# A change to a kernel

A Trainium2 kernel in raw Bass. Each change is traced through the code before it is run; then its result is given, and at the end why.

## The inputs

From the reference program:

~~~python
D_MODEL = 1024
BATCH = 1
SEQ = 1024
DEPTH = 1
GRID_W = 64
HEAD_DIM = 64
D_MIX = D_MODEL
A_HEADS = 8
A_KV_HEADS = 2
B_HEADS = 8
A_WIDTH = A_HEADS * HEAD_DIM
A_KV_WIDTH = A_KV_HEADS * HEAD_DIM
B_WIDTH = B_HEADS * HEAD_DIM
SPLITS = (A_WIDTH, A_KV_WIDTH, A_KV_WIDTH, A_WIDTH, B_WIDTH, B_WIDTH, B_WIDTH, B_WIDTH)
D_IN = sum(SPLITS)
Q_BLOCK = 128
AXIS_DIM = HEAD_DIM // 2
ROPE_PAIRS = AXIS_DIM // 2
ROPE_THETA = 10000.0
NA_KH = 8
NA_KW = 16
NA_COL_BLOCK = 16
NA_BAND = NA_COL_BLOCK + NA_KW
EPS = 1e-6
D_DN = 512
DN_HEADS = 4
DN_HEAD_DIM = 128
CONV_WIDTH = 4
CHUNK = 64
D_ATT = 512
ATT_HEADS = 8
ATT_HEAD_DIM = 64
DILATED_PATTERNS = ((128, 1), (512, 4), (2048, 16))
N_BUCKETS = 32
MAX_DISTANCE = 2048
D_MIX_2 = D_DN + D_ATT
D_IN_2 = 4 * D_DN + 2 * DN_HEADS + 4 * D_ATT
_drawn_inputs = setup_inputs
def setup_inputs(seed=0):
    out = dict(first_inputs(seed))
    for name, value in second_inputs(seed + 1).items():
        if name != "x":
            out[name + "_2"] = value
    return out
def setup_inputs(seed=0):
    import zlib
    import numpy as np
    out = dict(_drawn_inputs(seed))
    spreads = {}
    factors = {'norm_gain': 8.0,
     'q_norm_a': 8.0,
     'k_norm_a': 8.0,
     'na_rpb': 8.0,
     'q_norm_w_2': 8.0,
     'k_norm_w_2': 8.0,
     'rel_bias_2': 3.013}
    for name, (base, spread) in spreads.items():
        noise = np.random.default_rng([zlib.crc32(name.encode()), seed]).standard_normal(out[name].shape)
        drawn = base * np.exp(spread * noise) if base else spread * noise
        out[name] = __import__('jax').numpy.asarray(drawn.astype(out[name].dtype))
    for name, factor in factors.items():
        out[name] = (out[name] * factor).astype(out[name].dtype)
    return out
~~~

## The kernel

This version passes the check below. Parts that the changes do not touch are left out, as marked.

~~~python
from contextlib import ExitStack
import numpy as np
import concourse.bass as bass
from concourse import mybir
F32 = mybir.dt.float32
F32R = mybir.dt.float32r
ACT = mybir.ActivationFunctionType
ALU = mybir.AluOpType
AX = mybir.AxisListType
P = 128
SEQ = 1024
NT = SEQ // P
D = 1024
KT = D // P
HD = 64
EPS = 1e-6
NEG = -1.0e30
A_HEADS, A_KV, B_HEADS = 8, 2, 8
GROUP = A_HEADS // A_KV
D_IN = 3328
QA0, KA0, VA0, GA0, QB0, KB0, VB0, GB0 = 0, 512, 640, 768, 1280, 1792, 2304, 2816
GRID_W, ROWS = 64, 16
NA_KH, NA_KW = 8, 16
RIDX = 2 * NA_KH - 1
CIDX = 2 * NA_KW - 1
NA_LINE = 2 * GRID_W
# ... lines 27 to 30 left out
ATT_HEADS = 8
# ... lines 32 to 35 left out
class Kit:
    def __init__(self, nc, ctx, clears=True, side="left"):
        self.nc, self.ctx, self.owned, self.side = nc, ctx, [], side
        if clears:
            ctx.callback(self.retire)
    def retire(self):
        if self.owned:
            self.nc.clear_and_free_semaphores(self.owned)
            self.nc.all_engine_barrier()
    def sb(self, name, shape, dt=F32):
        return self.ctx.enter_context(self.nc.sbuf_tensor(name, shape, dt, side=self.side))
    def psum(self, name, shape=(P, 8, 512)):
        return self.ctx.enter_context(self.nc.psum_tensor(name, list(shape), F32))
    def sem(self, name):
        self.owned.append(self.nc.alloc_semaphore(name))
        return self.owned[-1]
    def sems(self, name, n):
        return [self.sem(f"{name}{i}") for i in range(n)]
def rows(ap, t, c0=0, c1=None):
    return ap[t * P:(t + 1) * P, c0:c1 if c1 is not None else ap.shape[1]]
class Part:
    def __init__(self, sync, gpsimd, tensor, scalar, vector, s, weights=None):
        self.weights = weights
        self.sync, self.gpsimd, self.tensor, self.scalar, self.vector, self.s = sync, gpsimd, tensor, scalar, vector, s
class Turner:
    def __init__(self, nc, k, tag, h, ident, hT_hi, hT_lo, ps, banks, h_ready):
        self.nc, self.ident, self.ps, self.banks = nc, ident, ps, banks
        self.hT_hi, self.hT_lo, self.h_of, self.h_ready = hT_hi, hT_lo, h, h_ready
        self.half_transposed = k.sem(tag + "half_transposed")
        self.hi_ready = k.sem(tag + "hi_ready")
        self.lo_ready = k.sem(tag + "lo_ready")
    def turn(self, pe, t):
        pe.wait_ge(self.h_ready, t + 1)
        for half in range(2):
# ... lines 70 to 79 left out
        for half in range(2):
# ... lines 81 to 84 left out
        for half in range(2):
# ... lines 86 to 90 left out
class Norm(Turner):
    def __init__(self, nc, k, tag, x_dram, gain_dram, ident, hT_hi, hT_lo, ps, x_ring, h_ring, gain):
        super().__init__(nc, k, tag, lambda t: h_ring[t % 2], ident, hT_hi, hT_lo, ps, (6, 7), k.sem(tag + "h_ready"))
        self.x_dram, self.gain_dram = x_dram, gain_dram
        self.x, self.h, self.gain = x_ring, h_ring, gain
        self.stat = k.sb(tag + "stat", [P, 4, NT])
        self.x_loaded = k.sems(tag + "x_loaded", len(x_ring))
        self.gain_loaded = k.sem(tag + "gain_loaded")
        self.squares_summed = k.sem(tag + "squares_summed")
        self.var_ready = k.sem(tag + "var_ready")
        self.std_ready = k.sem(tag + "std_ready")
        self.rstd_ready = k.sem(tag + "rstd_ready")
# ... lines 103 to 134 left out
class Chunk:
    def __init__(self, col0, width, by, chan=False, dst=None, spill=None, at=0, silu=False, scale=None,
                 before=None, more=0, more_dst=None):
        self.col0, self.width, self.by, self.chan, self.dst = col0, width, by, chan, dst
        self.spill, self.at, self.silu, self.scale = spill, at, silu, scale
        self.before = before
        self.more, self.more_dst = more, more_dst
        self.total = width + more
        self.jobs = 2 * (width // P) if chan else NT
class Projection:
    RING = 3
    LAG = 3
    def __init__(self, nc, k, tag, w_dram, chunks, hT_hi, hT_lo, ps, norm, more=0, banks=(0, 1, 2, 3, 4, 5)):
        self.norm, self.banks = norm, banks
        self.nc, self.w_dram, self.chunks, self.hi, self.lo, self.ps = nc, w_dram, chunks, hT_hi, hT_lo, ps
        self.raw = k.sb(tag + "w_raw", [P, KT, CW + more])
        self.w_hi = k.sb(tag + "w_hi", [P, 2, KT, CW + more], F32R)
        self.gains = k.sb(tag + "gains", [P, 2, HD]) if more else None
        self.w_lo = k.sb(tag + "w_lo", [P, 2, KT, CW + more], F32R)
# ... lines 154 to 159 left out
        self.job_done = k.sem(tag + "job_done")
        self.emptied = {"act": k.sem(tag + "emptied_by_act"), "dve": k.sem(tag + "emptied_by_dve")}
        self.stored = k.sems(tag + "stored", self.RING)
        self.jobs = []
# ... lines 164 to 193 left out
    def sync(self, sp, also=None):
# ... lines 195 to 226 left out
    def gpsimd(self, pool, first=2, end=None):
        for c in range(first, len(self.chunks) if end is None else end):
            self.split_lo(pool, self.nc.gpsimd, c)
    def multiply(self, pe, c, j, between=None):
        ch, n = self.chunks[c], self.number[c, j]
        w_hi, w_lo = self.w_hi[:, c % 2], self.w_lo[:, c % 2]
# ... lines 233 to 261 left out
    def empty(self, eng, by, c, j):
        ch, n = self.chunks[c], self.number[c, j]
        eng.wait_ge(self.job_done, n + 1)
# ... lines 265 to 332 left out
class QueryTurns:
    def __init__(self, nc, g, k, ps, bank):
        self.nc, self.g, self.ps, self.bank = nc, g, ps, bank
        self.units = [(t, h) for t in range(NT) for h in range(A_HEADS)]
        self.hi = k.sb("a_q_hi", [P, 2, 4 * P], F32R)
        self.lo = k.sb("a_q_lo", [P, 2, 4 * P], F32R)
        self.twice = k.sb("a_q_twice", [P, 2, 4, 2, HD])
        self.doubled = k.sem("a_q_doubled")
        self.transposed = k.sem("a_q_transposed")
        self.hi_ready = k.sem("a_q_hi_ready")
        self.lo_ready = k.sem("a_q_lo_ready")
        self.scores_ready = k.sem("a_scores_ready")
    def double(self, pool, grp):
# ... lines 346 to 349 left out
        self.nc.gpsimd.tensor_copy(self.twice[:, grp % 2, :, :, :],
                                   src.unsqueeze(2).to_broadcast([P, 4, 2, HD])).then_inc(self.doubled, 1)
# ... lines 352 to 359 left out
    def high(self, act, grp):
        act.wait_ge(self.transposed, grp + 1)
        if grp >= 2:
            act.wait_ge(self.scores_ready, 4 * (grp - 1))
        self.nc.scalar.copy(self.hi[:, grp % 2, :], self.ps[:, self.bank, :]).then_inc(self.hi_ready, 1)
    def low(self, dve, grp):
        dve.wait_ge(self.hi_ready, grp + 1)
        self.nc.vector.tensor_tensor(self.lo[:, grp % 2, :], self.ps[:, self.bank, :], self.hi[:, grp % 2, :].bitcast(F32),
                                     ALU.subtract).then_inc(self.lo_ready, 1)
def project_1_part(nc, g, k, ps, hT_hi, hT_lo, q_turns):
# ... lines 370 to 383 left out
    pr = Projection(nc, k, "p1_", g.w_in, chunks, hT_hi, hT_lo, ps, norm)
# ... lines 385 to 400 left out
    k_transposed = k.sem("k_transposed")
    kk_ready = k.sem("kk_ready")
    KEYS_AT, QUERIES_AT = 8, 10
    def sync(sp):
# ... lines 405 to 420 left out
        W = 4 * RIDX * NA_LINE
        for i in range(2):
            band = bass.AP(tensor=g.na_lines.tensor, offset=i * GRID_W * W + GRID_W - 1,
                           ap=[[W - 1, GRID_W], [NA_LINE, 4 * RIDX], [1, GRID_W]])
            sp.dma_start(g.na_table[i * GRID_W:(i + 1) * GRID_W, :, :], band).then_inc(na_loaded, 16)
        pr.sync(sp)
    def gpsimd(pool):
        pr.gpsimd(pool, 2, KEYS_AT + 1)
        pool.wait_ge(roped, NT)
        for n in range(2 * A_KV):
            kv, half = n // 2, n % 2
            if n >= 2:
                pool.wait_ge(k_transposed, n - 1)
            src = qkv[:, 4 * half:4 * half + 4, 512 + kv * HD:512 + (kv + 1) * HD]
            nc.gpsimd.tensor_copy(k_twice[:, n % 2, :, :, :],
                                  src.unsqueeze(2).to_broadcast([P, 4, 2, HD])).then_inc(k_doubled, 1)
        pr.gpsimd(pool, KEYS_AT + 1, QUERIES_AT + 1)
        for grp in range(2):
            q_turns.double(pool, grp)
        pr.gpsimd(pool, QUERIES_AT + 1)
    def tensor(pe):
        pe.wait_ge(g.ident_loaded, 32)
        pr.first_tensor(pe)
        for c in range(2, len(chunks)):
# ... lines 445 to 448 left out
            if c == QUERIES_AT:
                pe.wait_ge(kk_ready, 2 * A_KV)
                q_turns.turn(pe, 0)
    def turn_keys(pe, n):
# ... lines 453 to 458 left out
        last.then_inc(k_transposed, 1)
    def scalar(act):
        pr.first_scalar(act)
        for c in range(2, len(chunks)):
            pr.split_hi(act, c + 1)
            pr.empty_chunk(act, "act", c)
            if c == 3:
                act.wait_ge(var_ready, 1)
                nc.scalar.activation(stat[:, 1, :], stat[:, 0, :], ACT.Sqrt).then_inc(std_ready, 1)
    def vector(dve):
# ... lines 469 to 515 left out
        for n in range(2 * A_KV):
            kv, half = n // 2, n % 2
            dve.wait_ge(k_transposed, n + 1)
            both = g.kk[:, kv, half * 512:half * 512 + 512]
            step(nc.vector.tensor_copy(both, ps[:, 6 + n % 2, :]))
            lo = g.kk[HD:P, kv, half * 512:half * 512 + 512]
            nc.vector.tensor_tensor(lo, ps[HD:P, 6 + n % 2, :], lo.bitcast(F32), ALU.subtract).then_inc(kk_ready, 1)
        for c in range(len(chunks)):
            if c == len(chunks) - 1:
                q_turns.low(dve, 0)
            pr.empty_chunk(dve, "dve", c)
# ... lines 527 to 533 stand in the diff
    n_groups = n_units // 4
    q_hi, q_lo = q_turns.hi, q_turns.lo
# ... lines 536 to 543 stand in the diff
    fold_loaded = k.sem("a_fold_loaded")
    v_hi_ready = k.sem("a_v_hi_ready")
    v_lo_ready = k.sem("a_v_lo_ready")
    q_lo_ready, scores_ready = q_turns.lo_ready, q_turns.scores_ready
# ... lines 548 to 551 left out
    pt_lo_ready = k.sem("a_pt_lo_ready")
    values_done = k.sem("a_values_done")
    out_t_ready = k.sem("a_out_t_ready")
    folded = k.sem("a_folded")
# ... lines 556 to 568 stand in the diff
            grp, i = u // 4, u % 4
            pe.wait_ge(q_lo_ready, grp + 1)
            if u >= 2:
                pe.wait_ge(prob_ready, u - 1)
            else:
                pe.wait_ge(pr.emptied["dve"], pr.emptied_before(len(pr.jobs) - 2 * (1 - u), "dve"))
            for half in range(2):
                keys = g.kk[:, h // GROUP, half * 512:half * 512 + 512]
                bank = ps[:, 2 * (u % 2) + half, :]
                nc.tensor.matmul(bank, q_hi[:, grp % 2, i * P:(i + 1) * P], keys, start=True, stop=False)
                last = nc.tensor.matmul(bank, q_lo[:, grp % 2, i * P:(i + 1) * P], keys, start=False, stop=True)
            last.then_inc(scores_ready, 1)
        def turn_probs(u):
            pe.wait_ge(prob_ready, u + 1)
            for half in range(2):
                if u >= 1:
                    pe.wait_ge(pt_lo_ready, 2 * u + half - 1)
                for j in range(4):
                    c = 4 * half + j
                    last = nc.tensor.transpose(ps[:, 4 + half, j * P:(j + 1) * P],
                                               prob(u)[:, c // 2, (c % 2) * P:(c % 2) * P + P], g.ident[:, :])
                last.then_inc(half_transposed, 1)
        def values(grp, tiles):
            kv = units[4 * grp][1] // GROUP
            if tiles[0] == 0:
                pe.wait_ge(pt_lo_ready, 8 * (grp + 1))
                pe.wait_ge(v_lo_ready, kv + 1)
                if grp >= 1:
# ... lines 597 to 607 stand in the diff
            pe.wait_ge(out_t_ready, grp + 1)
            if grp == 0:
                pe.wait_ge(fold_loaded, 16)
# ... lines 611 to 616 left out
        q_turns.turn(pe, 1)
# ... lines 618 to 634 left out
    def vector(dve):
        def split_v(kv):
            v0 = 640 + kv * HD
            src = g.qkv_a[:, :, v0:v0 + HD]
            nc.vector.tensor_copy(v[:, kv, :, 0, :], src).then_inc(v_hi_ready, 1)
            dve.wait_ge(v_hi_ready, kv + 1)
            nc.vector.tensor_tensor(v[:, kv, :, 1, :], src, v[:, kv, :, 0, :].bitcast(F32),
                                    ALU.subtract).then_inc(v_lo_ready, 1)
        def row_max(u):
            dve.wait_ge(scores_ready, u + 1)
            s = ps[:, 2 * (u % 2):2 * (u % 2) + 2, :].rearrange("p b n -> p (b n)")
            nc.vector.tensor_reduce(stat[:, 0, u:u + 1], s, AX.X, ALU.max, negate=True).then_inc(max_ready, 1)
        def probs_low(u, half):
            grp, i = u // 4, u % 4
            dve.wait_ge(pt_hi_ready, 2 * u + half + 1)
            nc.vector.tensor_tensor(part(pt_lo, grp, half, i), ps[:, 4 + half, :].rearrange("p (c q) -> p c q", c=4),
                                    part(pt_hi, grp, half, i).bitcast(F32), ALU.subtract).then_inc(pt_lo_ready, 1)
        def copy_out(grp):
            dve.wait_ge(values_done, grp + 1)
# ... lines 654 to 669 left out
        for u in range(n_units + 7):
            grp = u // 4
            if u + 1 < n_units:
                row_max(u + 1)
            if u % 4 == 0 and grp + 1 < n_groups:
                q_turns.low(dve, grp + 1)
# ... lines 676 to 678 left out
                store(grp - 2)
            if u < n_units:
                probs_low(u, 0)
# ... lines 682 to 687 stand in the diff
            if u >= 2:
                act.wait_ge(half_transposed, 2 * (u - 1))
            s = ps[:, 2 * (u % 2):2 * (u % 2) + 2, :].rearrange("p b (c n) -> p (b c) n", c=2)
            nc.scalar.activation(prob(u), s, ACT.Exp, bias=stat[:, 0, u:u + 1],
                                 accum_out=stat[:, 1, u:u + 1]).then_inc(prob_ready, 1)
        def probs_high(u, half):
            grp, i = u // 4, u % 4
            if i == 0 and half == 0 and grp >= 3:
                act.wait_ge(values_done, grp - 2)
            act.wait_ge(half_transposed, 2 * u + half + 1)
            nc.scalar.copy(part(pt_hi, grp, half, i),
                           ps[:, 4 + half, :].rearrange("p (c q) -> p c q", c=4)).then_inc(pt_hi_ready, 1)
        q_turns.high(act, 0)
        exponentials(0)
        q_turns.high(act, 1)
        act.wait_ge(pr.job_done, len(pr.jobs))
        for u in range(n_units):
            probs_high(u, 0)
            probs_high(u, 1)
            if u + 1 < n_units:
# ... lines 708 to 715 stand in the diff
        q_turns = QueryTurns(nc, g, k, ps, 6)
        with ExitStack() as early_ctx:
            early = Kit(nc, early_ctx, clears=False)
            hT_hi = early.sb("hT_hi", [P, KT, SEQ], F32R)
# ... lines 720 to 726 stand in the diff
            project.sync(sp)
            attend.sync(sp)
        @block.gpsimd
        def _(pool):
            project.gpsimd(pool)
            attend.gpsimd(pool)
        @block.tensor
        def _(pe):
            project.tensor(pe)
            attend.tensor(pe)
        @block.scalar
        def _(act):
            project.scalar(act)
            attend.scalar(act)
        @block.vector
# ... lines 742 to 765 stand in the diff
    prob_ready = k.sem("b_prob_ready")
    turned_first = k.sem("b_turned_first")
    turned_second = k.sem("b_turned_second")
# ... lines 769 to 779 left out
    def send(sp, p, r0, r1):
        sp.wait_ge(out_stored, 2 * (ROWS * p + r1))
        for i in range(2):
            h = 2 * p + i
            dst = g.out_b[:, h * HD:(h + 1) * HD].rearrange("(r c) d -> c r d", c=GRID_W)[:, r0:r1, :]
            sp.dma_start(dst, out[i * HD:(i + 1) * HD, p % 2, r0:r1, :]).then_inc(pair_sent[p % 2], 16)
    def sync(sp):
# ... lines 787 to 789 left out
        for p in range(PAIRS):
            if 0 < p < 3:
                ws.load(sp, 2 * p + 2)
                ws.load(sp, 2 * p + 3)
# ... lines 794 to 817 stand in the diff
            nc.tensor.matmul(ps[:, u % 2, :], q_diag[:, u % 4, 0, :], hi, start=True, stop=False)
            nc.tensor.matmul(ps[:, u % 2, :], q_diag[:, u % 4, 0, :], lo, start=False, stop=False)
            nc.tensor.matmul(ps[:, u % 2, :], q_diag[:, u % 4, 1, :], hi, start=False, stop=True).then_inc(scores_ready, 1)
        def turn_probs(u):
            _, _, tiles, c0 = window(units[u][1])
# ... lines 823 to 858 left out
        pe.wait_ge(max_ready, n_units)
        op.turn(pe, 0)
        values(n_units - 1)
    def vector(dve):
        def bias_and_max(u):
            p, r = units[u]
            first = window(r)[0] - r + NA_KH - 1
            dve.wait_ge(scores_ready, u + 1)
# ... lines 867 to 878 left out
        def store(u):
            p, r = units[u]
# ... lines 881 to 883 left out
            dve.wait_ge(out_ready, u + 1)
            if r == 0 and p >= 2:
                dve.wait_ge(pair_sent[p % 2], 32)
# ... lines 887 to 901 stand in the diff
            if u % ROWS == 4 and u // ROWS + 1 < PAIRS:
                keys_low(u // ROWS + 1)
            if u % 6 == 5 and u // 6 < KT:
# ... lines 905 to 909 left out
            if u + 2 < n_units:
# ... lines 911 to 913 left out
    def scalar(act):
# ... lines 915 to 919 left out
        def empty_first(u):
# ... lines 921 to 923 left out
            nc.scalar.copy(prob_t[:, u % 2, 0:2 * P], ps[:, 2 * (u % 2) + 2, 0:2 * P]).then_inc(pt_first_ready, 1)
        def empty_second(u):
            n = window(units[u][1])[2] - 2
            act.wait_ge(turned_second, u + 1)
            nc.scalar.copy(prob_t[:, u % 2, 2 * P:(2 + n) * P], ps[:, 2 * (u % 2) + 3, 0:n * P]).then_inc(pt_second_by[1], 1)
# ... lines 929 to 936 stand in the diff
            if u % ROWS == 2 and u // ROWS + 1 < PAIRS:
                keys_high(u // ROWS + 1)
            if u % 6 == 3 and u // 6 < KT:
                ws.split_hi(act, nc.scalar.copy, u // 6)
# ... lines 941 to 943 left out
            if u + 2 < n_units:
# ... lines 945 to 947 left out
class WeightSplit:
    def __init__(self, nc, k, tag, w_dram, w_hi, w_lo, raw=None, other=None):
        self.nc, self.w_dram, self.hi, self.lo = nc, w_dram, w_hi, w_lo
        self.raw = k.sb(tag + "raw", [P, 2, D]) if raw is None else raw
        self.counted = 0 if other is None else KT
        self.loaded = k.sems(tag + "loaded", 2) if other is None else other.loaded
        self.hi_ready = k.sem(tag + "hi_ready") if other is None else other.hi_ready
        self.lo_ready = k.sem(tag + "lo_ready") if other is None else other.lo_ready
# ... lines 956 to 959 left out
    def split_hi(self, eng, copy, kt):
        eng.wait_ge(self.loaded[kt % 2], 8 * self.counted + 16 * (kt // 2 + 1))
        copy(self.hi[:, kt, :], self.raw[:, kt % 2, :]).then_inc(self.hi_ready, 1)
    def split_lo(self, eng, ops, kt):
        eng.wait_ge(self.hi_ready, self.counted + kt + 1)
        ops.tensor_tensor(self.lo[:, kt, :], self.raw[:, kt % 2, :], self.hi[:, kt, :].bitcast(F32),
                                     ALU.subtract).then_inc(self.lo_ready, 1)
class OutProjection:
    def __init__(self, nc, k, tag, g, ps, w_hi, w_lo, mixed, mixed_ready, hi, lo, other=None):
        self.nc, self.g, self.ps, self.w_hi, self.w_lo = nc, g, ps, w_hi, w_lo
        self.mixed, self.mixed_ready = mixed, mixed_ready
        self.swaps = False
        self.hi, self.lo = hi, lo
        self.counted = 0 if other is None else 2 * NT
        self.half_turned = k.sem(tag + "half_turned") if other is None else other.half_turned
        self.hi_ready = k.sem(tag + "mT_hi_ready") if other is None else other.hi_ready
        self.lo_ready = k.sem(tag + "mT_lo_ready") if other is None else other.lo_ready
        self.job_done = k.sem(tag + "job_done") if other is None else other.job_done
        self.job_emptied = k.sem(tag + "job_emptied") if other is None else other.job_emptied
    def turn(self, pe, t):
        for half in range(2):
# ... lines 981 to 989 left out
    def multiply(self, pe, t):
        pe.wait_ge(self.lo_ready, self.counted + 2 * t + 2)
        for half in range(2):
# ... lines 993 to 996 left out
            for kt in range(KT):
                hi, lo = self.hi[:, t % 2, kt, :], self.lo[:, t % 2, kt, :]
# ... lines 999 to 1001 left out
            last.then_inc(self.job_done, 1)
# ... lines 1003 to 1013 left out
    def split_hi(self, act, t):
        for half in range(2):
            n = 2 * t + half
            act.wait_ge(self.half_turned, self.counted + n + 1)
            if n >= 4:
                act.wait_ge(self.job_done, self.counted + 2 * (t - 1))
            self.nc.scalar.copy(self.part(self.hi, n), self.turned(n)).then_inc(self.hi_ready, 1)
    def split_lo(self, dve, t):
        for half in range(2):
            n = 2 * t + half
            dve.wait_ge(self.hi_ready, self.counted + n + 1)
            self.nc.vector.tensor_tensor(self.part(self.lo, n), self.turned(n), self.part(self.hi, n).bitcast(F32),
                                         ALU.subtract).then_inc(self.lo_ready, 1)
    def add_half(self, dve, t, half, y, x):
        n = 2 * t + half
        cols = slice(half * 512, half * 512 + 512)
        dve.wait_ge(self.job_done, self.counted + n + 1)
# ... lines 1031 to 1033 left out
        for half in range(2):
            self.add_half(dve, t, half, y, x)
class BiasLine:
    LINE = SEQ + P
    def __init__(self, k, nc, line_dram, onehot_d, rel_d, ps, banks, onehot_at, line_at):
        self.nc, self.line_dram, self.onehot_d, self.rel_d, self.ps = nc, line_dram, onehot_d, rel_d, ps
        self.banks = banks
        self.onehot = self.piece(onehot_at, 33)
        self.line = self.piece(line_at, ATT_HEADS)
        self.rel = k.sb("bl_rel", [33, ATT_HEADS])
        self.loaded = k.sem("bl_loaded")
        self.third_ready = k.sem("bl_third_ready")
        self.third_copied = k.sem("bl_third_copied")
        self.stored = k.sem("bl_stored")
# ... lines 1048 to 1062 left out
    def vector(self, dve):
        for p in range(3):
            dve.wait_ge(self.third_ready, p + 1)
            self.nc.vector.tensor_copy(self.line[:, p, :],
                                       self.ps[0:ATT_HEADS, self.banks[p % 2], 0:self.LINE // 3]).then_inc(self.third_copied, 1)
class Gates:
    def __init__(self, nc, g, k):
        self.nc, self.g = nc, g
        self.ab = k.sb("d_ab", [P, 2, DN_HEADS])
        self.beta, self.gg, self.cumulated, self.egc, self.be = (k.sb(n, [P, NT, DN_HEADS]) for n in
                                                          ("d_beta", "d_g", "d_gc", "d_egc", "d_be"))
        self.loaded = k.sem("gates_loaded")
        self.by_act = k.sem("gates_by_act")
        self.by_dve = k.sem("gates_by_dve")
        self.softplus_ready = k.sem("gates_softplus_ready")
        self.g_ready = k.sem("gates_g_ready")
        self.gc_summed = k.sem("gates_gc_summed")
        self.gc_ready = k.sem("gates_gc_ready")
        self.egc_ready = k.sem("gates_egc_ready")
        self.be_ready = k.sem("gates_be_ready")
        self.sent = k.sem("gates_sent")
        self.r = g.ba[:, :, :].rearrange("p t e -> p (t e)")[:, 0:NT * DN_HEADS]
    def share(self, t, upper, ps, bank):
        self.upper, self.ps, self.bank = upper, ps, bank
# ... lines 1087 to 1101 left out
    def scalar(self, act):
        sc = self.sc
        act.wait_ge(self.by_dve, 1)
        self.nc.scalar.activation(sc[:, 0], self.g.ba[:, :, 0:DN_HEADS], ACT.Exp, scale=-1.0).then_inc(self.by_act, 1)
        act.wait_ge(self.loaded, 32)
        self.nc.scalar.activation(sc[:, 6, 0, :], self.ab[:, 0, :], ACT.Exp).then_inc(self.by_act, 1)
        act.wait_ge(self.softplus_ready, 1)
        self.nc.scalar.activation(sc[:, 4], sc[:, 3], ACT.Exp).then_inc(self.by_act, 1)
        act.wait_ge(self.softplus_ready, 2)
        self.nc.scalar.activation(sc[:, 5], sc[:, 4], ACT.Ln).then_inc(self.by_act, 1)
# ... lines 1112 to 1153 left out
def project_part(nc, g, k, ps, w_hi, w_lo, gates, near, send):
# ... lines 1155 to 1202 left out
    def conv_chunk(i):
        def before(act, j):
# ... lines 1205 to 1218 left out
    pr = Projection(nc, k, "p2_", g.w_in2, chunks, w_hi, w_lo, ps, turner, more=8, banks=(3, 6, 7, 0, 1, 2))
# ... lines 1220 to 1222 left out
    def sync(sp, delta):
# ... lines 1224 to 1236 left out
                sp.wait_ge(y_stored[t % 2], 16 * (t // 2))
                sp.wait_ge(h_ready, t - 1)
            sp.dma_start(y[:, t % 2, :], rows(g.x, t)).then_inc(x_loaded[t % 2], 16)
# ... lines 1240 to 1246 stand in the diff
        for i in range(2):
            sp.wait_ge(near.s["sent"][i], (64, 64)[i])
        load_b(0)
        load_b(1)
        send(sp, 3, ROWS // 2, ROWS)
        load_x(0)
        load_x(1)
        sp.wait_ge(near.s["max_ready"], 64)
        sp.dma_start(final_gain, g.final_gain).then_inc(gains_loaded, 16)
        sp.dma_start(gain2, g.gain2).then_inc(gains_loaded, 16)
        sp.wait_ge(near.s["sent"][1], 96)
# ... lines 1258 to 1281 left out
    def gpsimd(pool):
        def mix(t):
            pool.wait_ge(gate_loaded[t % 2], 16 * (t // 2 + 1))
            nc.gpsimd.tensor_tensor(gate[:, t % 2, 0:512], att_tok[:, t, 0:512], gate[:, t % 2, 0:512],
                                    ALU.mult).then_inc(mixed_a_ready, 1)
            pool.wait_ge(b_loaded[t % 2], 16 * (t // 2 + 1))
            gate_b = gate[:, t % 2, 512:D]
            if t < 2:
                gate_b = gate_b.rearrange("p (n c) -> p n c", n=2)
            nc.gpsimd.tensor_tensor(gate_b, early_b[t] if t < 2 else out_b[:, t % 2, :], gate_b,
                                    ALU.mult).then_inc(mixed_b_ready, 1)
        for t in range(NT):
            mix(t)
            if t == 4:
                pr.gpsimd(pool, 0, 1)
        pr.gpsimd(pool, 1, 6)
        pool.wait_ge(line.stored, 16)
        nc.gpsimd.memset(conv_in[:, :, 0:3], 0.0).then_inc(pads_zeroed, 1)
        pr.gpsimd(pool, 6)
    def tensor(pe):
# ... lines 1302 to 1308 left out
        for t in range(NT):
            if t == 1:
                pe.wait_ge(near.s["out_stored"], 128)
# ... lines 1312 to 1341 left out
    def scalar(act):
# ... lines 1343 to 1372 left out
        act.wait_ge(op.job_done, 2 * NT)
# ... lines 1374 to 1498 left out
    pr.l2_ready = l2_ready
    pr.l2_summed, pr.out = l2_summed, op
    pr.first = First(op, gate_loaded, b_loaded, x_loaded, near.weights)
    return Part(sync, gpsimd, tensor, scalar, vector, {}), pr
def delta_part(nc, g, k, ps, gates, projection):
# ... lines 1504 to 1516 left out
    S = k.sb("d_S", [P, H4, P])
# ... lines 1518 to 1622 left out
    def tensor(pe, following):
        class front:
            @staticmethod
            def keys(t):
# ... lines 1627 to 1718 left out
        class rec:
# ... lines 1720 to 1746 left out
            def attend(t):
# ... lines 1748 to 1758 left out
    def vector(dve, following):
        class front:
# ... lines 1761 to 1767 left out
            def keys(t):
# ... lines 1769 to 1840 left out
        class rec:
# ... lines 1842 to 1859 left out
            def attend(t):
# ... lines 1861 to 1878 left out
    def scalar(act, following):
        class front:
# ... lines 1881 to 1918 left out
            def keys(t):
# ... lines 1920 to 1958 left out
        class rec:
# ... lines 1960 to 1968 left out
            def attend(t):
# ... lines 1970 to 1979 left out
    def gpsimd(pool, following):
# ... lines 1981 to 1984 left out
        class front:
# ... lines 1986 to 1989 left out
            def keys(t):
# ... lines 1991 to 2046 left out
        class rec:
# ... lines 2048 to 2063 left out
            def attend(t):
# ... lines 2065 to 2082 left out
ORDER = (7, 0, 6, 1, 5, 2, 4, 3)
def causal_part(nc, g, k, ps, w_hi, w_lo, delta):
    units = [(h, i) for h in range(ATT_HEADS) for i in ORDER]
    n_units = len(units)
    PREP_AT = (0, 1, 3, 4)
    PREP_BANK = 3
    v, table, kk, q_hi, q_lo = g.c_v, g.c_table, g.c_kk, g.c_q_hi, g.c_q_lo
    prob, prob_t, twice = g.c_prob, g.c_prob_t, g.c_twice
# ... lines 2091 to 2097 left out
    high_ready = k.sem("c_high_ready")
    low_ready = k.sem("c_low_ready")
    scores_ready = k.sem("c_scores_ready")
# ... lines 2101 to 2173 left out
    def tensor(pe, out):
# ... lines 2175 to 2241 left out
        pe.wait_ge(max_ready, n_units)
# ... lines 2243 to 2245 left out
    def vector(dve, out):
        def low(h, part):
            bank = prep_bank(h, part)
            dve.wait_ge(high_ready, 4 * h + part + 1)
            if part < 2:
                dst = half_of(kk, h, part)[HD:P, :]
                nc.vector.tensor_tensor(dst, ps[HD:P, bank, :], dst.bitcast(F32), ALU.subtract).then_inc(low_ready, 1)
            else:
                nc.vector.tensor_tensor(half_of(q_lo, h, part), ps[:, bank, :], half_of(q_hi, h, part).bitcast(F32),
                                        ALU.subtract).then_inc(low_ready, 1)
        def bias_and_max(u):
            h, i = units[u]
            width = P * blocks(u)
            dve.wait_ge(scores_ready, u + 1)
# ... lines 2260 to 2266 left out
        def empty(u):
            for piece, (first, end) in enumerate(pieces(u)):
                n = turn_number[u, piece]
                if emptier(u, piece) == "dve":
# ... lines 2271 to 2273 left out
                    nc.vector.tensor_copy(prob_t[:, u % 3, first * P:end * P],
                                          ps[:, 4 + n % 2, 0:(end - first) * P]).then_inc(pt_by["dve"], 1)
# ... lines 2276 to 2310 left out
    def scalar(act, out):
        def high(h, part):
            act.wait_ge(prep_turned, 4 * h + part + 1)
            if h >= 2:
                act.wait_ge(scores_ready, NT * (h - 1))
            dst = half_of(kk if part < 2 else q_hi, h, part)
            nc.scalar.copy(dst, ps[:, prep_bank(h, part), :]).then_inc(high_ready, 1)
# ... lines 2318 to 2322 left out
        def empty(u):
            for piece, (first, end) in enumerate(pieces(u)):
                n = turn_number[u, piece]
                if emptier(u, piece) == "act":
# ... lines 2327 to 2329 left out
                    nc.scalar.copy(prob_t[:, u % 3, first * P:end * P],
                                   ps[:, 4 + n % 2, 0:(end - first) * P]).then_inc(pt_by["act"], 1)
# ... lines 2332 to 2349 left out
class First:
    def __init__(self, op, gate_loaded, b_loaded, x_loaded, weights):
        self.op, self.gate_loaded, self.b_loaded, self.x_loaded, self.weights = op, gate_loaded, b_loaded, x_loaded, weights
class Out2:
    pass
def out_2_part(nc, g, k, ps, w_hi, w_lo, causal, first):
# ... lines 2356 to 2410 left out
    def gpsimd(pool):
        steps = 0
        def step(op_):
            nonlocal steps
            steps += 1
            op_.then_inc(dn_step, 1)
            pool.wait_ge(dn_step, steps)
        pool.wait_ge(fac_ready, 1)
        pool.wait_ge(norm_loaded, 16)
        for t in range(NT):
            if t < 2:
                pool.wait_ge(causal.s["max_ready"], N - NT * (1 - t))
            m = mixed[:, t % 2, 0:512].rearrange("p (h c) -> p h c", h=DN_HEADS)
            src = g.vT[:, :, t * P:(t + 1) * P]
            if t >= 2:
                pool.wait_ge(op.half_turned, op.counted + 2 * (t - 1))
            step(nc.gpsimd.tensor_tensor(m, src, fac[:, 3, t, :].unsqueeze(2).to_broadcast([P, DN_HEADS, DK]), ALU.mult))
            step(nc.gpsimd.tensor_tensor(m, m, norm_w[:, :].unsqueeze(1).to_broadcast([P, DN_HEADS, DK]), ALU.mult))
            pool.wait_ge(z_loaded[t % 2], LOADED + 32 * (t // 2 + 1))
            nc.gpsimd.tensor_tensor(mixed[:, t % 2, 0:512], mixed[:, t % 2, 0:512], z[:, t % 2, :],
                                    ALU.mult).then_inc(dn_mixed, 1)
# ... lines 2432 to 2441 left out
    def scalar(act):
        for t in range(NT):
            op.split_hi(act, t)
# ... lines 2445 to 2469 left out
    def vector(dve):
        op.split_lo(dve, 0)
        for t in range(NT):
            if t + 1 < NT:
                op.split_lo(dve, t + 1)
            if t + 2 < NT:
                mix(dve, t + 2)
            dve.wait_ge(x_loaded[t % 2], LOADED + 16 * (t // 2 + 1))
            if t >= 2:
                dve.wait_ge(y_stored[t % 2], 16 * (t // 2))
            op.add_residual(dve, t, y[:, t % 2, :], x[:, t % 2, :])
    out = Out2()
# ... lines 2482 to 2494 stand in the diff
        g.vT = values.sb("vT", [P, 4, SEQ])
        heads_ctx = ctx.enter_context(ExitStack())
        heads = Kit(nc, heads_ctx, clears=False, side="right")
        with ExitStack() as turned:
            t = Kit(nc, turned, clears=False, side="right")
            g.mT_hi = t.sb("o1_mT_hi", [P, 2, KT, P], F32R)
            g.mT_lo = t.sb("o1_mT_lo", [P, 2, KT, P], F32R)
        g.kT = heads.sb("kT", [P, 4, SEQ])
        g.qT = heads.sb("qT", [P, 4, SEQ])
        with ExitStack() as early_ctx:
            early = Kit(nc, early_ctx, clears=False)
            gates = g.gates
            project, projection = project_part(nc, g, early, ps, w_hi, w_lo, gates, near, send)
# ... lines 2508 to 2510 left out
        with ExitStack() as delta_ctx:
            early = Kit(nc, delta_ctx, clears=False)
# ... lines 2513 to 2517 left out
        w_hi = k.sb("w_out2_hi", [P, KT, D], F32R)
        w_lo = k.sb("w_out2_lo", [P, KT, D], F32R)
# ... lines 2520 to 2622 left out
def build(nc, g):
# ... lines 2624 to 2629 left out
    with ExitStack() as top:
# ... lines 2631 to 2641 left out
        g.ident_loaded = whole.sem("ident_loaded")
        near_ctx = ExitStack()
        first = Kit(nc, near_ctx, clears=False, side="right")
# ... lines 2645 to 2660 stand in the diff
    ang_r = (t // GRID_W).astype(np.float32)[:, None] * inv[None]
    ang_c = (t % GRID_W).astype(np.float32)[:, None] * inv[None]
    ang = np.concatenate([ang_r, ang_r, ang_c, ang_c], -1)
# ... lines 2664 to 2666 left out
    q = np.arange(GRID_W)[:, None]
    kc = np.arange(GRID_W)[None]
    start = np.clip(q - NA_KW // 2, 0, GRID_W - NA_KW)
# ... lines 2670 to 2713 left out
~~~

## The check

Each version is built for the chip and then run in the instruction-level simulator with its race detector on. The run must end, and the outputs must be finite and agree with the reference within bounds. A version can fail by a data race, a semaphore race, a deadlock, NaN or inf, wrong values, a read of memory that it has not written, or a refusal by the build. The simulator fills memory that was never written with NaN and refuses most reads of bytes that still belong to an earlier tile. The race detector takes semaphore waits and drains, with what follows from them, as order. Queue order serves between TensorE's matmuls and transposes, except in the row-tile case below; on another engine it does not order a compute instruction's write after an earlier compute instruction's read, whatever the distance. It also counts as data races, when nothing orders them, two engines on one PSUM bank and 32-partition quadrant, reads included; two matmuls from different row tiles of one tiling mode into one bank and quadrant; and two Pool instructions in which different Q7 cores both read or both write the same 16 partitions, the cores being counted from each operand's start partition. A wait on an engine's compute instruction covers its earlier compute instructions. Most reads of SBUF or PSUM bytes last written under another tensor's name are refused, padding included.

## Change 1, to the kernel above

~~~diff
--- before.py
+++ after.py
@@ -527,7 +527,7 @@
     part = Part(sync, gpsimd, tensor, scalar, vector, {"k_transposed": k_transposed, "kk_ready": kk_ready})
     part.projection = pr
     return part
-def attention_a_part(nc, g, k, ps, q_turns, before):
+def attention_a_part(nc, g, k, ps, q_turns, before, pt_1, front):
     pr = before.projection
     units = q_turns.units
     n_units = len(units)
@@ -536,8 +536,8 @@
     v = k.sb("a_v", [P, A_KV, NT, 2, HD], F32R)
     def prob(u):
         return g.tok[:, 4 * (u % 2):4 * (u % 2) + 4, 768:1024]
-    pt_hi = k.sb("a_pt_hi", [P, 3, NT, 4 * P], F32R)
-    pt_lo = k.sb("a_pt_lo", [P, 3, NT, 4 * P], F32R)
+    pt_hi, pt_lo = ([k.sb(f"a_pt_{n}0", [P, NT, 4 * P], F32R), mid, k.sb(f"a_pt_{n}2", [P, NT, 4 * P], F32R)]
+                    for n, mid in zip(("hi", "lo"), pt_1))
     out_t = k.sb("a_out_t", [P, 4 * P])
     fold = k.sb("a_fold", [P, HD])
     stat = k.sb("a_stat", [P, 3, n_units])
@@ -556,13 +556,14 @@
     recip_ready = k.sem("a_recip_ready")
     out_stored = k.sem("a_out_stored")
     def sync(sp):
-        sp.wait_ge(before.s["k_transposed"], 2 * A_KV)
+        sp.wait_ge(pr.job_done, len(pr.jobs))
         sp.dma_start(fold[:, :], g.fold_d).then_inc(fold_loaded, 16)
     def gpsimd(pool):
         for grp in range(2, n_groups):
             q_turns.double(pool, grp)
+        front.gpsimd(pool)
     def part(t, grp, half, i):
-        return t[:, grp % 3, 4 * half:4 * half + 4, i * P:(i + 1) * P]
+        return t[grp % 3][:, 4 * half:4 * half + 4, i * P:(i + 1) * P]
     def tensor(pe):
         def scores(u):
             t, h = units[u]
@@ -597,11 +598,11 @@
                     pe.wait_ge(out_stored, grp)
             for c in tiles:
                 if c >= 1:
-                    nc.tensor.matmul(ps[0:HD, 7, :], v[:, kv, c, 0, :], pt_lo[:, grp % 3, c, :], start=False, stop=False)
+                    nc.tensor.matmul(ps[0:HD, 7, :], v[:, kv, c, 0, :], pt_lo[grp % 3][:, c, :], start=False, stop=False)
                 last = nc.tensor.matmul(ps[:, 7, :], v[:, kv, c, :, :].rearrange("p a d -> p (a d)"),
-                                        pt_hi[:, grp % 3, c, :], start=(c == 0), stop=(c == NT - 1))
+                                        pt_hi[grp % 3][:, c, :], start=(c == 0), stop=(c == NT - 1))
                 if c == 0:
-                    nc.tensor.matmul(ps[0:HD, 7, :], v[:, kv, c, 0, :], pt_lo[:, grp % 3, c, :], start=False, stop=False)
+                    nc.tensor.matmul(ps[0:HD, 7, :], v[:, kv, c, 0, :], pt_lo[grp % 3][:, c, :], start=False, stop=False)
             if tiles[-1] == NT - 1:
                 last.then_inc(values_done, 1)
         def turn_back(grp):
@@ -682,6 +683,10 @@
                 probs_low(u, 1)
             if 1 <= u <= A_KV:
                 split_v(u - 1)
+            if u == n_units - 1:
+                front.zero(dve)
+            if u == n_units + 2:
+                front.vector(dve)
     def scalar(act):
         def exponentials(u):
             act.wait_ge(max_ready, u + 1)
@@ -708,8 +713,10 @@
                 exponentials(u + 1)
             if u % 4 == 3 and u // 4 + 2 < n_groups:
                 q_turns.high(act, u // 4 + 2)
+        act.wait_ge(values_done, n_groups - 2)
+        front.scalar(act)
     return Part(sync, gpsimd, tensor, scalar, vector, {})
-def stage_first(nc, g):
+def stage_first(nc, g, near):
     with ExitStack() as ctx:
         k = Kit(nc, ctx)
         ps = k.psum("f_ps")
@@ -720,7 +727,12 @@
             hT_lo = early.sb("hT_lo", [P, KT, SEQ], F32R)
             project = project_1_part(nc, g, early, ps, hT_hi, hT_lo, q_turns)
             k.owned += early.owned
-        attend = attention_a_part(nc, g, k, ps, q_turns, project)
+        with ExitStack() as pt_ctx:
+            aside = Kit(nc, pt_ctx, clears=False, side="right")
+            pt_1 = [aside.sb(f"a_pt_{n}1", [P, NT, 4 * P], F32R) for n in ("hi", "lo")]
+        front = NearFront(nc, g, near)
+        front.signals(k)
+        attend = attention_a_part(nc, g, k, ps, q_turns, project, pt_1, front)
         block = ctx.enter_context(nc.Block())
         @block.sync
         def _(sp):
@@ -742,24 +754,66 @@
         def _(dve):
             project.vector(dve)
             attend.vector(dve)
-def neighbourhood_part(nc, g, k, ps, w_hi, w_lo):
+    return front
+class NearFront:
+    SLOTS = 4
+    W = NA_KH * GRID_W
+    def __init__(self, nc, g, k):
+        self.nc, self.g, self.k = nc, g, k
+        self.q_diag = k.sb("b_q_diag", [P, self.SLOTS, 2, P], F32R)
+        self.k_hi = k.sb("b_k_hi", [P, 2, SEQ], F32R)
+        self.k_lo = k.sb("b_k_lo", [P, 2, SEQ], F32R)
+        self.prob = k.sb("b_prob", [P, 2, self.W + 2 * GRID_W])
+        self.prob_t = k.sb("b_prob_t", [P, 2, 5 * P])
+    def signals(self, k):
+        self.zeroed = k.sem("b_zeroed")
+        self.placed = k.sem("b_first_placed")
+        self.high_ready = k.sem("b_first_high_ready")
+        self.low_ready = k.sem("b_first_low_ready")
+    def place(self, pool, u, placed, count):
+        p, r = u // ROWS, u % ROWS
+        for i in range(2):
+            half = slice(i * HD, (i + 1) * HD)
+            q = self.g.qbT[half, p, r * GRID_W:(r + 1) * GRID_W]
+            hi = self.q_diag[half, u % self.SLOTS, 0, half]
+            self.nc.gpsimd.tensor_copy(hi, q).then_inc(placed, 1)
+            pool.wait_ge(placed, count + 2 * i + 1)
+            self.nc.gpsimd.tensor_tensor(self.q_diag[half, u % self.SLOTS, 1, half], q, hi.bitcast(F32),
+                                         ALU.subtract).then_inc(placed, 1)
+            pool.wait_ge(placed, count + 2 * i + 2)
+    def keys_high(self, p):
+        return self.nc.scalar.copy(self.k_hi[:, p % 2, :], self.g.kbT[:, p, :])
+    def keys_low(self, p):
+        return self.nc.vector.tensor_tensor(self.k_lo[:, p % 2, :], self.g.kbT[:, p, :], self.k_hi[:, p % 2, :].bitcast(F32),
+                                            ALU.subtract)
+    def gpsimd(self, pool):
+        pool.wait_ge(self.zeroed, 2)
+        for u in range(self.SLOTS):
+            self.place(pool, u, self.placed, 4 * u)
+    def scalar(self, act):
+        self.keys_high(0).then_inc(self.high_ready, 1)
+    def zero(self, dve):
+        prob = self.prob
+        self.nc.vector.memset(prob[:, :, :], 0.0).then_inc(self.zeroed, 1)
+        dve.wait_ge(self.zeroed, 1)
+        self.nc.vector.tensor_copy(self.q_diag[:, :, :, :].rearrange("p n a c -> p (n a) c"),
+                                   prob[:, 0, 0:P].unsqueeze(1).to_broadcast([P, 2 * self.SLOTS, P])).then_inc(self.zeroed, 1)
+    def vector(self, dve):
+        dve.wait_ge(self.high_ready, 1)
+        self.keys_low(0).then_inc(self.low_ready, 1)
+def neighbourhood_part(nc, g, k, ps, w_hi, w_lo, front):
     ws = WeightSplit(nc, k, "b_w_", g.w_out, w_hi, w_lo)
     PAIRS = B_HEADS // 2
     units = [(p, r) for p in range(PAIRS) for r in range(ROWS)]
     n_units = len(units)
     W = NA_KH * GRID_W
     v = k.sb("b_v", [P, NT, 512])
-    q_diag = k.sb("b_q_diag", [P, 4, 2, P], F32R)
-    k_hi = k.sb("b_k_hi", [P, 2, SEQ], F32R)
-    k_lo = k.sb("b_k_lo", [P, 2, SEQ], F32R)
+    q_diag, k_hi, k_lo, prob, prob_t = front.q_diag, front.k_hi, front.k_lo, front.prob, front.prob_t
     k_hi_ready = k.sem("b_k_hi_ready")
     k_lo_ready = k.sem("b_k_lo_ready")
-    prob = k.sb("b_prob", [P, 2, W + 2 * GRID_W])
-    prob_t = k.sb("b_prob_t", [P, 2, 5 * P])
     out = k.sb("b_out", [P, 2, ROWS, HD])
     stat = k.sb("b_stat", [P, 3, n_units])
     v_loaded = k.sem("b_v_loaded")
-    q_zeroed = k.sem("b_q_zeroed")
     q_placed = k.sem("b_q_placed")
     scores_ready = k.sem("b_scores_ready")
     max_ready = k.sem("b_max_ready")
@@ -794,24 +848,17 @@
             if p < PAIRS - 1:
                 send(sp, p, 0, ROWS)
     def gpsimd(pool):
-        pool.wait_ge(q_zeroed, 2)
-        for u, (p, r) in enumerate(units):
-            if u >= 4:
-                pool.wait_ge(scores_ready, u - 3)
-            for i in range(2):
-                half = slice(i * HD, (i + 1) * HD)
-                q = g.qbT[half, p, r * GRID_W:(r + 1) * GRID_W]
-                hi = q_diag[half, u % 4, 0, half]
-                nc.gpsimd.tensor_copy(hi, q).then_inc(q_placed, 1)
-                pool.wait_ge(q_placed, 4 * u + 2 * i + 1)
-                nc.gpsimd.tensor_tensor(q_diag[half, u % 4, 1, half], q, hi.bitcast(F32), ALU.subtract).then_inc(q_placed, 1)
-                pool.wait_ge(q_placed, 4 * u + 2 * i + 2)
+        for u in range(front.SLOTS, n_units):
+            pool.wait_ge(scores_ready, u - front.SLOTS + 1)
+            front.place(pool, u, q_placed, 4 * (u - front.SLOTS))
     def tensor(pe, op):
         def scores(u):
             p, r = units[u]
             r0 = window(r)[0]
-            pe.wait_ge(q_placed, 4 * u + 4)
-            pe.wait_ge(k_lo_ready, p + 1)
+            if u >= front.SLOTS:
+                pe.wait_ge(q_placed, 4 * (u - front.SLOTS) + 4)
+            if p >= 1:
+                pe.wait_ge(k_lo_ready, p)
             if u >= 2:
                 pe.wait_ge(max_ready, u - 1)
             hi, lo = (t[:, p % 2, r0 * GRID_W:r0 * GRID_W + W] for t in (k_hi, k_lo))
@@ -887,15 +934,8 @@
             nc.vector.tensor_scalar(out[:, p % 2, r, :], ps[:, 6 + u % 2, 0:HD], stat[:, 2, u:u + 1],
                                     None, ALU.mult).then_inc(out_stored, 2)
         def keys_low(p):
-            dve.wait_ge(k_hi_ready, p + 1)
-            nc.vector.tensor_tensor(k_lo[:, p % 2, :], g.kbT[:, p, :], k_hi[:, p % 2, :].bitcast(F32),
-                                    ALU.subtract).then_inc(k_lo_ready, 1)
-        nc.vector.memset(prob[:, :, :], 0.0).then_inc(q_zeroed, 1)
-        dve.wait_ge(q_zeroed, 1)
-        nc.vector.tensor_copy(q_diag[:, :, :, :].rearrange("p n a c -> p (n a) c"),
-                              prob[:, 0, 0:P].unsqueeze(1).to_broadcast([P, 8, P])).then_inc(q_zeroed, 1)
-        keys_low(0)
-        dve.wait_ge(q_zeroed, 2)
+            dve.wait_ge(k_hi_ready, p)
+            front.keys_low(p).then_inc(k_lo_ready, 1)
         bias_and_max(0)
         bias_and_max(1)
         for u in range(n_units):
@@ -929,8 +969,7 @@
         def keys_high(p):
             if p >= 2:
                 act.wait_ge(scores_ready, ROWS * (p - 1))
-            nc.scalar.copy(k_hi[:, p % 2, :], g.kbT[:, p, :]).then_inc(k_hi_ready, 1)
-        keys_high(0)
+            front.keys_high(p).then_inc(k_hi_ready, 1)
         exponentials(0)
         exponentials(1)
         for u in range(n_units):
@@ -1240,7 +1279,7 @@
         def store(t):
             sp.wait_ge(y_ready, t + 1)
             sp.dma_start(rows(g.x1, t), y[:, t % 2, :]).then_inc(y_stored[t % 2], 16)
-        sp.wait_ge(near.s["k_lo_ready"], 4)
+        sp.wait_ge(near.s["k_lo_ready"], B_HEADS // 2 - 1)
         load_gate(0)
         load_gate(1)
         send(sp, 3, 0, ROWS // 2)
@@ -2482,13 +2521,13 @@
     out.sync, out.gpsimd, out.tensor, out.scalar, out.vector = sync, gpsimd, tensor, scalar, vector
     out.turn, out.mix, out.factors, out.factors_end, out.root = op.turn, mix, factors, factors_end, root
     return out
-def stage_second(nc, g, w_hi, w_lo, out_weights, near_ctx):
+def stage_second(nc, g, w_hi, w_lo, out_weights, near_ctx, front):
     with ExitStack() as ctx:
         k = Kit(nc, ctx)
         ps = k.psum("s_ps")
         with ExitStack() as early_ctx:
             early = Kit(nc, early_ctx, clears=False)
-            near, send = neighbourhood_part(nc, g, early, ps, w_hi, w_lo)
+            near, send = neighbourhood_part(nc, g, early, ps, w_hi, w_lo, front)
             k.owned += early.owned
         near_ctx.close()
         values = Kit(nc, ctx, clears=False, side="right")
@@ -2645,16 +2684,14 @@
         g.na_table = first.sb("na_table", [P, 4 * RIDX, GRID_W])
         g.qbT = first.sb("qbT", [P, 4, SEQ])
         g.kbT = first.sb("kbT", [P, 4, SEQ])
-        with ExitStack() as keys_ctx:
-            keys = Kit(nc, keys_ctx, side="right")
-            g.kk = keys.sb("kk", [P, A_KV, SEQ], F32R)
-            stage_first(nc, g)
+        g.kk = first.sb("kk", [P, A_KV, SEQ], F32R)
+        front = stage_first(nc, g, first)
         g.gates = Gates(nc, g, whole)
         out_weights = ExitStack()
         both = Kit(nc, out_weights, clears=False)
         w_hi = both.sb("w_out_hi", [P, KT, D], F32R)
         w_lo = both.sb("w_out_lo", [P, KT, D], F32R)
-        stage_second(nc, g, w_hi, w_lo, out_weights, near_ctx)
+        stage_second(nc, g, w_hi, w_lo, out_weights, near_ctx, front)
 def shape_constants():
     t = np.arange(SEQ)
     inv = (np.float32(10000.0) ** (-np.arange(16, dtype=np.float32) * np.float32(2.0 / 32))).astype(np.float32)
~~~

### Trace

1. Hunks in order.
- `attention_a_part`: takes `pt_1` and `front`. `pt_hi`/`pt_lo` become lists of three tiles, the middle one from outside.
- `sync`: the `fold` load waits for all of `pr.job_done` instead of `k_transposed`.
- Pool, DVE and ACT tails gain `front.gpsimd`, `front.zero` (u == 63), `front.vector` (u == 66) and `front.scalar` after `values_done >= 14`.
- `stage_first`: allocates `pt_1` on the right, frees it, then allocates the `NearFront` tiles.
- `NearFront`: holds `q_diag`, `k_hi`, `k_lo`, `prob`, `prob_t`, four semaphores, and the placing and splitting code.
- `neighbourhood_part`: drops the first zeroing, the first four placings and pair 0's keys. Counts shift by 16 (`q_placed`) and by 1 (`k_hi_ready`, `k_lo_ready`).
- `project_part`: `k_lo_ready` 4 becomes 3. `build`: `kk` stays in `first`.

2. Bytes shared on the right. `pt_1` is two tiles of 8·512·4 = 16384 bytes, 32768 together. The front tiles take 4096 + 8192 + 8192 + 5120 + 5120 = 30720. Counting from the freed edge, `q_diag` and `k_hi` lie over hi1, `k_lo` straddles hi1 and lo1, and `prob` and `prob_t` lie over lo1. Each front write therefore needs the last use of slot 1 to be over.

3. Last use of slot 1. There are 64 units and 16 groups. Groups with `grp % 3 == 1` are 1, 4, 7, 10, 13; group 14 uses slot 2 and group 15 slot 0. `values_done >= 14` means group 13's value matmuls have finished, on an engine whose matmuls complete in program order. `act.wait_ge(values_done, n_groups - 2)` is exactly 14, so `k_hi` is safe to write. DVE's own reads of hi1 in `probs_low` precede `pt_lo_ready`, which `values` waits for at `8 * (grp + 1)`, so those reads are covered too.

4. Does `front.zero` at u = 63 come too early? It prints no wait on `values_done`. DVE's loop is `range(n_units + 7)`, last u = 70, and it must reach `store(15)` through `store(grp - 2)` with grp = 17, that is u in 68..70. The phase u % 4 is then at most 2, so group 13 is handled at u ≤ 62. `copy_out(13)` carries `dve.wait_ge(values_done, grp + 1)` = 14, and a store follows its copy-out. The exact line is left out, but the loop bounds imply this order.

5. `zero` itself. The memset of `prob` increments `zeroed` to 1, DVE waits for 1, and the broadcast copy into `q_diag` makes it 2. Eight blocks of 128 columns match `2 * SLOTS`. The copy reads `prob` under the name that wrote it.

6. `front.vector` at u = 66 waits for `high_ready` 1, which ACT posts after `values_done` 14. ACT needs only PE's group 13 and its own loop, and neither depends on DVE past u = 63. No cycle forms. `k_lo` over lo1 is ordered through the same chain.

7. Pool. `front.gpsimd` waits for `zeroed` 2, then `place` runs u = 0..3 with counts 0, 4, 8, 12; each half waits on its own increments, ending at 16. `qbT` was filled by ACT or DVE in projection. DVE's increment covers its earlier writes, and DVE has waited for `pt_hi_ready`, a later ACT instruction. SBUF operands only, so Pool may touch them. ACT's read of `kbT` follows DVE's `max_ready` in the same way.

8. Stage two counts. Pool at u = 4 waits for `scores_ready` 1 and places with count 0; at u = 63 it waits for 60 and uses count 236, ending at 240. PE waits for `4 * 59 + 4` = 240. Keys: p = 1 makes `k_hi_ready` 1 and `k_lo_ready` 1, and `scores` waits for p. At p = 2, `keys_high` waits for `scores_ready` 16 before overwriting slot 0. The final count is 3 = `B_HEADS // 2 - 1`, the same instruction as the former 4.

9. Removed waits. `q_zeroed` 2 on DVE guarded `prob` against `bias_and_max`; both zeroing instructions now sit in the earlier stage, before `retire` and its `all_engine_barrier`. Scores for u < 4 and pair 0 rest on that boundary, as `qbT` and `kbT` already did. The block's closing code is not printed.

10. Left layout of attention A. `v` takes 8 KiB and the four remaining pt tiles 64 KiB, so `out_t`, `fold` and `stat` sit near 72 to 77 KiB instead of about 104 to 107. The 64 KiB of hT lies below that, so they meet projection buffers such as weights. `fold` now waits for every `job_done`, which covers PE's weight reads. `stat` is written after `scores_ready` 1, and that follows every projection matmul on PE. pt writes follow ACT's `job_done` wait.

11. Could `pt_1` on the right reach the top of the freed projection area, for instance a spill ring that a DMA still reads? Those allocations (lines 154 to 159 and 370 to 400) are left out, so the total cannot be formed.

12. Second stage layout. `out` moves down by 30720 bytes on the left, and `near_ctx` now frees 38912 more bytes (`kk` and front) that `project_part` may cover. `load_x` and the gain loads come before `sent[1]` 96, so a destination over `out` would race. Their addresses are in lines 1155 to 1202, left out. No printed line puts them there.

13. Names. `q_zeroed` has no printed use left, `W` is still defined in `neighbourhood_part`, and `t[grp % 3][:, ...]` matches the list in every printed use.

14. Weighing. Every printed count, slot and reuse closes. The riskiest new access is `front.zero` over slot 1, closed by `dve.wait_ge(values_done, grp + 1)` for group 13 at u ≤ 62. The remaining doubt is a data race from moved addresses, which the printed lines do not show. The forecast is that the version passes.

Verdict before the run: it passes the check (chance of passing: 66 in 100).

### Result

The version passed the check.

## Why change 1 passed

A near version failed with a data race:

~~~text
RaceCondition: Single-core race (core 0)
WRITE(a_fold) without proper synchronization with prior op READ(p1_w_hi) which is PE instruction #1936, but this WRITE is only synchronized with PE instructions through #1904. The current op is SDMA packets on HWDGE queue of SP (qSPDynamicHW) engines 0,1,2,3,4,5,6,7,8,9,10,11,12,13,14,15 (#78 on engine 0).
Prior Instruction I-2351 :  PE Matmult out=[dt.float32@f_ps_set+2560:[[4096, 128], [1, 512]]] in=[dt.float32r@hT_lo_set+2560:[[8192, 128], [1, 512]], dt.float32r@p1_w_hi_set+512:[[4096, 128], [1, 128]]] start_tensor_calc=False stop_tensor_calc=False tile_size=(128, 128) tile_position=(0, 0) 
[cut]
~~~

From that version to this one:

~~~diff
--- before.py
+++ after.py
@@ -557,5 +557,5 @@
     out_stored = k.sem("a_out_stored")
     def sync(sp):
-        sp.wait_ge(before.s["k_transposed"], 2 * A_KV)
+        sp.wait_ge(pr.job_done, len(pr.jobs))
         sp.dma_start(fold[:, :], g.fold_d).then_inc(fold_loaded, 16)
     def gpsimd(pool):
@@ -1280,5 +1280,5 @@
             sp.wait_ge(y_ready, t + 1)
             sp.dma_start(rows(g.x1, t), y[:, t % 2, :]).then_inc(y_stored[t % 2], 16)
-        sp.wait_ge(near.s["k_lo_ready"], 4)
+        sp.wait_ge(near.s["k_lo_ready"], B_HEADS // 2 - 1)
         load_gate(0)
         load_gate(1)
~~~

The easiest place to break was `fold`. Moving the two middle `pt` tiles to the right shortens the left stack by 2 × 16384 = 32768 bytes. That brings `a_fold` down over projection buffers that PE is still reading. The line that keeps it right is `sp.wait_ge(pr.job_done, len(pr.jobs))`, placed before the `fold` load.

The near version waited for `k_transposed` there. Its message names the pair: the DMA write of `a_fold` against matmul #1936, which reads `p1_w_hi`, with order established only through PE #1904. The key turns come before the last chunks, so their semaphore leaves later weight reads open. `job_done` counts every projection job. The Trainium skill's PSUM page says engine-attached updates fire on completion and that matmuls complete in program order, so the last count covers all those reads. The deciding rule, that a write must be ordered after earlier reads of the same bytes, comes from the check, as the message shows.

The second differing line matters too. `keys_low` now runs only for p = 1, 2, 3, so `k_lo_ready` ends at 3. A wait for 4 could never be met. That hang is not run, because the race was reported first.

The trace in hindsight. The forecast was right. Step 10 decided it: `fold` falls on projection weights and now waits for every job. Step 8 has the other differing line right, a final count of 3.

One number in step 10 is false: "near 72 to 77 KiB". `out_t`, `fold` and `stat` take 2048 + 256 + 768 bytes, so the range is 72 to 75 KiB, matching its own 104 to 107. The conclusion is unaffected.

Step 4 inferred the place of `copy_out` and `store` from loop bounds, the exact lines being left out. Steps 11 and 12 rested on left-out allocations. The pass settles those doubts in the simulator: no race over the spill area or over `out` was reported. It settles nothing about the chip.

To carry over. When tiles move to the other side of a stack allocator, every tile stacked above them on the old side shifts. For each one, check that the wait before its first write, DMA loads included, covers the last use, read or write, of the buffers now beneath it.
